# A change to a kernel

A Trainium2 kernel in raw Bass. Each change is traced through the code before it is run; then its result is given, and at the end why.

## The inputs

From the reference program:

~~~python
D_MODEL = 1024
BATCH = 1
SEQ = 256
DEPTH = 1
GRID_W = 64
CTX_LEN = 256
RET_HEADS = 8
RET_QK_DIM = 128
RET_V_DIM = 256
RET_QK = RET_HEADS * RET_QK_DIM
RET_V = RET_HEADS * RET_V_DIM
RET_CHUNK = 128
ROPE_BASE = 10000.0
CONV_DIM = D_MODEL
CONV_WIDTH = 31
N_BRANCHES = 2
N_GROUPS = 4
EXPERTS_PER_GROUP = 8
N_EXPERTS = N_GROUPS * EXPERTS_PER_GROUP
EXPERT_TOP_K = 2
EXPERT_FF = 512
LN_EPS = 1e-5
ALPHA = (2.0 * DEPTH) ** 0.25
BETA = (8.0 * DEPTH) ** -0.25
Q_OFF = 0
K_OFF = Q_OFF + RET_QK
V_OFF = K_OFF + RET_QK
G_OFF = V_OFF + RET_V
GLU_OFF = G_OFF + RET_V
GATE_OFF = GLU_OFF + 2 * CONV_DIM
IN_COLS = GATE_OFF + N_BRANCHES * D_MODEL
DEPTH_2 = 2
N_MIXERS = 2
RMS_EPS = 1e-6
GMLP_EXPAND = 2
GMLP_WIDTH = GMLP_EXPAND * D_MODEL
GMLP_CHUNK = 128
GMLP_GROUPS = 8
GMLP_GROUP_WIDTH = GMLP_WIDTH // GMLP_GROUPS
HEAD_DIM = 64
HEADS_PER_GROUP = D_MODEL // HEAD_DIM
DILATED_GROUPS = ((128, 1), (512, 4), (2048, 16))
N_DIL_GROUPS = len(DILATED_GROUPS)
def setup_inputs(seed=0):
    out = dict(first_inputs(seed))
    for name, value in second_inputs(seed + 1).items():
        if name != "x":
            out[name + "_2"] = value
    return out
def setup_inputs(seed=0):
    import zlib
    import numpy as np
    out = dict(_drawn_inputs(seed))
    spreads = {}
    factors = {'b_ada': 5.249,
     'b_in': 8.0,
     'conv_dw_b': 8.0,
     'conv_ln_g': 26.051,
     'conv_ln_b': 49.476,
     'b_conv_out': 32.61,
     'b_mix_out': 21.913,
     'b_router_grp': 22.998,
     'b_router_exp': 28.041,
     'a_ln_b_2': 5.443,
     'ret_decay_fwd': 3.601,
     'ret_decay_bwd': 3.572,
     'ln1_b': 2.957,
     'ln2_b': 3.235}
    for name, (base, spread) in spreads.items():
        noise = np.random.default_rng([zlib.crc32(name.encode()), seed]).standard_normal(out[name].shape)
        drawn = base * np.exp(spread * noise) if base else spread * noise
        out[name] = __import__('jax').numpy.asarray(drawn.astype(out[name].dtype))
    for name, factor in factors.items():
        out[name] = (out[name] * factor).astype(out[name].dtype)
    return out
~~~

## The kernel

This version passes the check below. Parts that the changes do not touch are left out, as marked.

~~~python
from contextlib import ExitStack
import numpy as np
import concourse.bass as bass
from concourse import mybir
F32 = mybir.dt.float32
F32R = mybir.dt.float32r
ALU = mybir.AluOpType
ACT = mybir.ActivationFunctionType
AX_X = mybir.AxisListType.X
P = 128
T = 256
NT = T // P
D = 1024
KC = D // P
W = 512
HALF_K = 512
UC = HALF_K // P
H = 8
DK = 128
DV = 256
# ... lines 21 to 28 left out
HD = 64
DIL = 3
LN_EPS = 1e-5
RMS_EPS = 1e-6
ALPHA = 2.0 ** 0.25
RING = 6
ARENA = 53200 - RING * UC * W
FLAG_AT = 16512
RING_AT = FLAG_AT + 32
ARENA_AT = RING_AT + 4 * RING * UC * W
# ... lines 39 to 44 stand in the diff
VCOLS = [4, 5, 6, 7]
QCOLS = [0, 1]
GCOLS = [8, 9, 10, 11]
GATECOLS = [16, 17, 18, 19]
BCOLS = list(range(12)) + [12, 13, 14, 15, 18, 19, 16, 17]
BKIND = (["q", "q", "k", "k", "v", "v"] * 2) + ["q", "q", "k", "k", "z", "z", "v", "v"]
BGROUP = [0] * 6 + [1] * 6 + [2] * 8
BIDX = [0, 1] * 10
def attention_slots():
    after = {t: [] for t in range(20)}
    for g, first in ((0, 5), (1, 11), (2, 16)):
        for c in range(4):
            for stage, name in enumerate(("scores", "turn", "values")):
                t = first + c + stage
                late = t > 19 or (g == 2 and name == "values")
                after[19 if late else t].append(((3 + stage, c) if late else (2 - stage, c), name, g, c))
    return {t: [s[1:] for s in sorted(steps)] for t, steps in after.items()}
def build(nc, a, out):
    with ExitStack() as ctx:
        sems = {}
        def S(name):
            if name not in sems:
                sems[name] = ctx.enter_context(nc.semaphore(name))
            return sems[name]
        arena = nc.alloc_sbuf_tensor_at("arena", [P, ARENA], F32, offset=ARENA_AT)
        at = [0]
        def carve(*shape, on=None):
            n = int(np.prod(shape))
            o = at[0] if on is None else on
            if on is None:
                at[0] += n
                assert at[0] <= ARENA, at[0]
            v = arena[:, o:o + n]
            if len(shape) == 2:
                v = v.rearrange("p (a b) -> p a b", a=shape[0])
            if len(shape) == 3:
                v = v.rearrange("p (a b c) -> p a b c", a=shape[0], b=shape[1])
            if len(shape) == 4:
                v = v.rearrange("p (a b c d) -> p a b c d", a=shape[0], b=shape[1], c=shape[2])
            return v, o
        def single_pass(name, *shape, on=None):
            return nc.alloc_sbuf_tensor_at(name, [P] + list(shape), F32R, offset=RING_AT if on is None else ARENA_AT + 4 * on)
        ring = nc.alloc_sbuf_tensor_at("ring", [P, RING, UC, W], F32, offset=RING_AT)
        aux, _ = carve(AUXN, W)
        x, _ = carve(NT, D)
        XT, o_XT = carve(16, T)
        XT2, o_XT2 = carve(8, T)
# ... lines 92 to 100 left out
        consts, o_cn = carve(3 * NT * T + 2 * T + 2 * NT * P + 4 * NT * HD + DIL * 2 * P + P)
        small, o_sm = carve(836)
        conv, _ = carve(KC, T, on=o_ml)
        cz, _ = carve(NT, D, on=o_zp)
        mod_ctx, _ = carve(2048, on=o_S)
        z_tok, _ = carve(2, NT, W, on=o_S + 2048)
        roped, _ = carve(2, NT, W, on=o_XT2)
        o_lo, _ = carve(NT, 4 * DV, on=o_kc)
        o_hi, _ = carve(NT, 4 * DV, on=o_XT2)
        sg, _ = carve(NT, H * DV, on=o_vc)
        gates, _ = carve(NT, 2048, on=o_v)
        mod_tail, _ = carve(4096, on=o_S)
        u_lat, _ = carve(NT, D, on=o_v)
        u_ctx, _ = carve(NT, D, on=o_v + 2048)
        x_ctx, _ = carve(NT, D, on=o_vc)
        s_lat, _ = carve(KC, P, on=o_qT)
        s_ctx, _ = carve(KC, P, on=o_kT)
# ... lines 118 to 151 left out
        ps = ctx.enter_context(nc.psum_tensor("ps", [P, 8, W], F32))
        def pair(p):
            return ps[:, 2 * p:2 * p + 2, :]
        units = []
        first = {}
# ... lines 157 to 169 left out
        n_before = len(units)
        first["moe"] = n_before
        n_moe = 6 * NE
        units += [None] * n_moe
        stream("a", a["a_w_in_2"][0], [4, 5, 6, 7, 0, 1, 2, 3, 8, 9, 10, 11], 2)
# ... lines 175 to 180 stand in the diff
            w = a["w_exp_gate"] if kind == "gate" else a["w_exp_up"]
            return w[0, bass.ds(e, 1), HALF_K * j:HALF_K * (j + 1), :].rearrange("e (k p) c -> p (e k) c", p=P)
        def end_of(name, t, nk=2):
            return first[name] + (t + 1) * nk
# ... lines 185 to 187 left out
        def bring(key, vec, unit):
            row_of[key] = len(rows)
            rows.append(vec)
            row_after.setdefault(unit, []).append(len(rows) - 1)
        def vec(name, c, i=0):
            return a[name][i:i + 1, W * c:W * (c + 1)]
# ... lines 194 to 278 left out
        take("moe_y0", 2)
        take("moe_y1", 3)
        for c in range(2):
            bring(("ln2_g", c), vec("ln2_g", c), first["a"])
            bring(("ln2_b", c), vec("ln2_b", c), first["a"])
        for c in range(2):
            bring(("pre0", c), vec("norm_pre_2", c, 0), first["a"] + 5)
        for c in range(2):
            take_side(("aT", c))
        for t in range(8):
            take_main(("a", t))
        for c in range(4):
            bring(("a_ln_g", c), vec("a_ln_g_2", c), first["a"] + (8 if c < 2 else 14))
            bring(("a_ln_b", c), vec("a_ln_b_2", c), first["a"] + (8 if c < 2 else 14))
# ... lines 293 to 334 left out
        def freed(ins, key):
            ins.then_inc(S("pair_free%d" % plan[key][0]), 1)
        def buf(key):
            return pair(plan[key][0])
        def heads_T(t, tt):
            return slice(4 * t, 4 * t + 4), slice(P * tt, P * (tt + 1))
        free0 = o_XT2 + 2048
        b_qT, _ = carve(2, KC, T, on=o_XT)
        b_kT, _ = carve(2, KC, T, on=free0)
        b_v, _ = carve(NT, D, on=free0 + 4096)
# ... lines 345 to 354 stand in the diff
        b_q, _ = carve(NT, HEADS, on=o_sm + 288)
        a_v, _ = carve(NT, 2048, on=free0)
        a_u, _ = carve(NT, 2048, on=free0 + 4096)
        a_z, _ = carve(NT, 2048, on=free0 + 8192)
        a_ws, _ = carve(KC, P, on=free0 + 12288)
        a_wsT, _ = carve(KC, P, on=free0 + 13312)
# ... lines 361 to 367 stand in the diff
        he, _ = carve(FF, on=free0 + 1536)
        heT_hi = single_pass("heT_hi", FF // P, SLOTS, on=free0 + 2048)
        heT_lo = single_pass("heT_lo", FF // P, SLOTS, on=free0 + 11264)
        ye_hi = single_pass("ye_hi", D, on=free0 + 2560)
        ye_lo = single_pass("ye_lo", D, on=free0 + 5008)
        slot_weight, _ = carve(2, on=free0 + 14740)
        weighted, _ = carve(T, on=free0 + 14744)
        w_hi = single_pass("w_hi", HI, UC, W, on=free0 + 15000)
        w_lo = single_pass("w_lo", RING, UC, W)
        assert free0 + 15000 + HI * UC * W <= o_S
        sel, _ = carve(NT, SLOTS, on=free0 + 3584)
        selw, _ = carve(NT, SLOTS, on=free0 + 3840)
        selT = single_pass("selT", T, on=free0 + 4096)
        iota, _ = carve(T, on=free0 + 4352)
        before, _ = carve(P, on=free0 + 4608)
        ones, _ = carve(P, on=free0 + 4736)
        hits, _ = carve(NT, NE, on=free0 + 4864)
        slot_of, _ = carve(NT, NE, on=free0 + 4928)
        most, _ = carve(2, on=free0 + 4992)
        flag_f = arena[0:1, free0 + 5000:free0 + 5001]
        comb, _ = carve(NT, NE, on=free0 + 6144)
        rt, o_rt = carve(1024, on=free0 + 6300)
        h_tok, _ = carve(NT, D, on=free0 + 8192)
        assert free0 + 8192 + 2048 <= o_v + 4096
        norm_eps = [LN_EPS] * H + [LN_EPS, LN_EPS, LN_EPS, RMS_EPS, LN_EPS, RMS_EPS, RMS_EPS, RMS_EPS]
        OFF = {"": 0, "_b": NE}
        MOE_NORM = H + 2
        block = ctx.enter_context(nc.Block())
        @block.sync
        def _(sp):
# ... lines 398 to 404 left out
            sp.dma_start(lg[:, 0:H], a["ret_decay_fwd"].broadcast_to([P, H])).then_inc(S("load_df"), 16)
            sp.dma_start(lg[:, H:2 * H], a["ret_decay_bwd"].broadcast_to([P, H])).then_inc(S("load_db"), 16)
# ... lines 407 to 414 stand in the diff
                        sp.wait_ge(S("row_used"), r - AUXN + 1)
                    sp.dma_start(aux[:, r % AUXN, :], rows[r].broadcast_to([P, W])).then_inc(S("row_full%d" % (r % AUXN)), 16)
            for n in range(n_before):
                unit(n, units[n])
                rows_for(n)
                if n == n_before - 1:
                    sp.wait_ge(S("unit_done"), end_of("conv", 1))
# ... lines 422 to 433 left out
            def expert_units(r, e0, base, shift):
                for j, kind in enumerate(("gate", "gate", "up", "up", "down", "down")):
                    n = base + j
                    if shift is None:
                        wait = n - RING + 1
                    else:
                        wait = shift * 6 + (n - RING + 1)
                    sp.wait_ge(S("unit_done" + r), wait)
                    sp.dma_start(ring[:, n % RING], moe_src(kind, e0, j % 2)).then_inc(S("w_full%d%s" % (n % RING, r)), 16)
# ... lines 443 to 446 left out
            with sp.If(more > 0):
                sp.wait_ge(S("unit_done"), n_before + n_moe)
                for j, kind in enumerate(("gate", "gate", "up", "up", "down", "down")):
                    sp.dma_start(ring[:, j], moe_src(kind, 0, j % 2)).then_inc(S("w_full%d_b" % j), 16)
# ... lines 451 to 453 left out
            for n in range(n_before + n_moe, len(units)):
                if n == first["a"]:
                    sp.wait_ge(S("unit_done"), n)
# ... lines 457 to 465 left out
        def _(pe):
            def claim(key):
                p, k = plan[key]
                if k > 1:
                    pe.wait_ge(S("pair_free%d" % p), k - 1)
                return pair(p)
            def weights(n):
                pe.wait_ge(S("w_full%d" % (n % RING)), 16 * (n // RING + 1))
                return ring[:, n % RING]
            def gemm(name, t, key, lhs, nk=2, moving=NT):
                o = claim(key)
                for j in range(nk):
                    n = first[name] + nk * t + j
                    w = weights(n)
                    for tt in range(moving):
# ... lines 481 to 486 stand in the diff
            def xt2(k, tt):
                return XT2[:, k, P * tt:P * (tt + 1)]
            def turn(key, src, sem, value=1):
                o = claim(key)
                for tt in range(NT):
                    for j in range(4):
                        mm = pe.transpose(o[:, tt, P * j:P * (j + 1)], src(tt, j), ident)
                mm.then_inc(S(sem), 1)
# ... lines 495 to 501 left out
            for k in range(KC):
                mm = pe.transpose(o[:, 1, 32 * k:32 * (k + 1)], rows32[:, P * k:P * (k + 1)], ident[0:32, 0:32])
            mm.then_inc(S("rows_turned"), 1)
# ... lines 505 to 507 left out
            for s in range(2):
                pe.wait_ge(S("u_ready"), s + 1)
                src = (u_lat, u_ctx)[s]
# ... lines 511 to 523 left out
            def gemm_both(name, t):
                for s in range(2):
                    o = claim("%s_%s%d" % (name, ("lat", "ctx")[s], t))
                    for j in range(2):
                        n = first[name] + 2 * t + j
                        w = weights(n)
                        for tt in range(NT):
                            for c in range(UC):
                                mm = pe.matmul(o[:, tt, :], XT[:, 8 * s + UC * j + c, P * tt:P * (tt + 1)], w[:, c, :],
                                               start=(j == 0 and c == 0), stop=(j == 1 and c == UC - 1))
                        if s == 1:
                            mm.then_inc(S("unit_done"), 1)
                    if s == 0:
                        mm.then_inc(S("lat_done"), 1)
# ... lines 538 to 552 left out
            for i in range(4):
                o = claim(("S", i))
                for h in (2 * i, 2 * i + 1):
                    pe.wait_ge(S("k_decayed"), h + 1)
                    kd = tmp[:, h % 2, :].rearrange("p (t d n) -> p t d n", t=NT, d=2)
                    for d in range(2):
                        for tt in range(NT):
                            mm = pe.matmul(o[:, h % 2, DV * d:DV * (d + 1)], kd[:, tt, d, :],
# ... lines 561 to 565 left out
            def ret_scores(i):
                o = claim(("sc", i))
                for h in (2 * i, 2 * i + 1):
                    for mt in range(NT):
                        mm = pe.matmul(o[:, h % 2, T * mt:T * (mt + 1)], kT[:, h, P * mt:P * (mt + 1)], qT[:, h, :],
                                       start=True, stop=True)
                mm.then_inc(S("ret_scored"), 1)
            def ret_values(i):
                o = claim(("av", i))
                for h in (2 * i, 2 * i + 1):
                    pe.wait_ge(S("ret_masked"), h + 1)
                    A = tmp[:, h % 2, :].rearrange("p (m n) -> p m n", m=NT)
                    Q = tmp[:, 4 + h % 2, :].rearrange("p (d n) -> p d n", d=2)
                    for nt in range(NT):
# ... lines 580 to 582 left out
                        for d in range(2):
                            mm = pe.matmul(o[:, h % 2, DV * nt:DV * (nt + 1)], Q[:, d, P * nt:P * (nt + 1)],
# ... lines 585 to 632 left out
            for tt in range(NT):
                for k in range(KC):
                    mm = pe.matmul(o[:, tt, 0:36], xt2(k, tt), wr[:, k, :], start=(k == 0), stop=(k == KC - 1))
# ... lines 636 to 645 left out
            def wide_product(bank, lhs_hi, lhs_lo, n, base, e, r, begin, end):
# ... lines 647 to 655 left out
                for c in range(UC):
                    mm = pe.matmul(ps[:, bank, :], lhs_hi(c), w_lo[:, (base + n) % RING, c, :], start=False, stop=(end and c == UC - 1))
# ... lines 658 to 660 left out
            def gather(half, e, r):
                for k in range(4):
                    for tt in range(NT):
                        mm = pe.matmul(ps[:, (2, 0)[half], P * k:P * (k + 1)],
# ... lines 665 to 667 left out
            def turn_selection(r):
                for tt in range(NT):
                    mm = pe.transpose(ps[:, 3, P * tt:P * (tt + 1)], selw[:, tt, :], ident)
                mm.then_inc(S("sel_turned"), 1)
            def scatter(begin, r):
                for tt in range(NT):
                    for j in range(2):
                        pe.matmul(y[tt][:, j, :], selT[:, P * tt:P * (tt + 1)], ye_hi[:, W * j:W * (j + 1)],
                                  start=begin, stop=False, skip_group_check=True)
                        mm = pe.matmul(y[tt][:, j, :], selT[:, P * tt:P * (tt + 1)], ye_lo[:, W * j:W * (j + 1)],
                                       start=False, stop=False, skip_group_check=True)
                mm.then_inc(S("scattered"), 1)
            def expert(e, base, r, head, tail, begin):
# ... lines 681 to 697 left out
                for j in range(FF // P):
                    mm = pe.transpose(ps[:, 3, P * j:P * (j + 1)], he[:, P * j:P * (j + 1)], ident)
                mm.then_inc(S("h_turned"), 1)
# ... lines 701 to 733 left out
            pe.wait_ge(S("a_in_ready"), 1)
            for c in range(2):
                turn(("aT", c), lambda tt, j: h_tok[:, tt, W * c + P * j:W * c + P * (j + 1)], "aT_turned")
# ... lines 737 to 743 stand in the diff
                o = claim(("wsT", c))
                for j in range(4):
                    mm = pe.transpose(o[:, 0, P * j:P * (j + 1)], a_ws[:, 4 * c + j, :], ident)
                if c == 1:
                    mm = pe.transpose(o[:, 1, 0:KC], a_bsr, ident[0:KC, 0:KC])
                mm.then_inc(S("wsT_turned"), 1)
            pe.wait_ge(S("wsT_ready"), 2)
            pe.wait_ge(S("v_normed"), 1)
            for i in range(4):
                o = claim(("sv", i))
                for tt in range(NT):
                    for g in (2 * i, 2 * i + 1):
                        mm = pe.matmul(o[:, tt, 256 * (g % 2):256 * (g % 2 + 1)], a_wsT[:, g, :],
# ... lines 757 to 770 stand in the diff
            for c in range(2):
# ... lines 772 to 778 stand in the diff
                    turn(("bqk", t - 1), lambda tt, j: b_rope[:, (n_rope - 1) % 2, tt, P * j:P * (j + 1)], "b_turned")
                for act, g, c in slots[t]:
                    if act == "scores":
                        if c == 0:
                            for key in [("bqk", tq) for tq in range(20) if BKIND[tq] in "qk" and BGROUP[tq] == g]:
                                pair_evacuated(pe, key)
                        for i in range(2):
                            o = claim((act, g, c, i))
                            for hh in range(2):
                                h = 4 * c + 2 * i + hh
                                r = slice(HD * (h % 2), HD * (h % 2) + HD)
                                for tt in range(NT):
                                    n = P * (tt + 1)
                                    mm = pe.matmul(o[:, hh, P * tt:P * tt + n], b_qT[r, g % 2, h // 2, P * tt:P * (tt + 1)],
                                                   b_kT[r, g % 2, h // 2, 0:n], start=True, stop=True)
                            mm.then_inc(S("b_scored"), 1)
                    elif act == "turn":
                        pe.wait_ge(S("b_probs"), 4 * (4 * g + c) + 4)
                        for i in range(2):
                            o = claim((act, g, c, i))
                            for hh in range(2):
                                for s in range(3):
                                    mm = pe.transpose(o[:, hh, P * s:P * (s + 1)], b_p[:, 2 * i + hh, P * s:P * (s + 1)], ident)
                            mm.then_inc(S("b_p_turned"), 1)
                    else:
                        for i in range(2):
                            pair_evacuated(pe, ("turn", g, c, i))
                        if c == 0:
                            for tv in range(20):
                                if BKIND[tv] == "v" and BGROUP[tv] == g:
                                    pair_evacuated(pe, ("b", tv))
# ... lines 810 to 816 stand in the diff
                            mm = pe.matmul(o[:, 1, HD * hh:HD * (hh + 1)], pT[:, 2 * P:3 * P], b_v[:, 1, cols], start=False, stop=True)
                        mm.then_inc(S("b_valued"), 1)
            pe.wait_ge(S("b_o_ready"), 1)
            for c in range(2):
                turn(("oT", c), lambda tt, j: b_z[:, tt, W * c + P * j:W * c + P * (j + 1)], "oT_turned")
# ... lines 822 to 828 stand in the diff
            def link(ins):
                chain[0] += 1
# ... lines 831 to 833 left out
            def row_done(key=None):
                if key is None:
# ... lines 836 to 839 left out
            def free_pair(key):
                dve.sem_inc(S("pair_free%d" % plan[key][0]), 1)
# ... lines 842 to 845 left out
            def row_stats(src, width):
# ... lines 847 to 851 left out
                for tt in range(NT):
                    ins = dve.bn_aggr(mv[:, tt, :], stats[:, tt, 0:n, :])
                    if tt == 1:
                        norms[0] += 1
                        ins.then_inc(S("stats_ready"), 1)
# ... lines 857 to 883 left out
                dve.tensor_tensor(mv[:, :, 1], sq, mv[:, :, 1], ALU.add).then_inc(S("stats_ready"), 1)
# ... lines 885 to 933 left out
            for t in range(4):
# ... lines 935 to 937 left out
                for m, dst in enumerate((mod_lat, mod_ctx)):
                    if t < 2:
                        ins = dve.tensor_tensor(dst[:, W * t:W * (t + 1)], p_[:, m, :], row, ALU.add)
                    else:
                        ins = dve.scalar_tensor_tensor(dst[:, W * t:W * (t + 1)], p_[:, m, :], 1.0, row, ALU.add, ALU.add)
# ... lines 943 to 987 left out
            def rope_four(t, ready):
# ... lines 989 to 999 left out
                for tt in range(NT):
                    ins = dve.tensor_tensor(roped[:, t, tt, :], roped[:, t, tt, :], tmp[:, 2 + tt, :], ALU.add)
# ... lines 1002 to 1053 left out
            def mask_scores(i):
                dve.wait_ge(S("ret_scored"), i + 1)
                for h in (2 * i, 2 * i + 1):
# ... lines 1057 to 1059 left out
                    Q = tmp[:, 4 + h % 2, :].rearrange("p (d n) -> p d n", d=2)
# ... lines 1061 to 1065 left out
            def head_norm(i):
                o = buf(("av", i))
                for h in (2 * i, 2 * i + 1):
# ... lines 1069 to 1081 left out
                    dst = (o_lo, o_hi)[h // 4]
# ... lines 1083 to 1120 left out
            for t in range(8):
                row = row_ready(dve, ("ada_tail", t))
                dve.wait_ge(S("unit_done"), end_of("ada_tail", t))
                src = buf(("ada_tail", t))[:, 0, :]
                dst = mod_tail[:, W * t:W * (t + 1)]
# ... lines 1126 to 1135 left out
            for t in range(2):
# ... lines 1137 to 1144 left out
                ins = dve.tensor_tensor(v, v, gates[:, :, W * t:W * (t + 1)], ALU.add)
# ... lines 1146 to 1269 left out
            def output_left(e, j, base, r):
                dve.wait_ge(S("ye_hi"), (e + OFF[r]) * 2 + (j + 1))
                half = slice(W * j, W * (j + 1))
                dve.scalar_tensor_tensor(ye_lo[:, half], ps[:, 1 + j, :], slot_weight[:, 0:1], ye_hi[:, half].bitcast(F32),
                                         ALU.mult, ALU.subtract).then_inc(S("ye_lo"), 1)
            def expert(e, base, r, rd, tail):
# ... lines 1276 to 1279 left out
                dve.wait_ge(S("unit_done" + r), e * 6 + (base + 3))
                dve.tensor_scalar(selT[:, :], ps[:, 3, 0:T], 0.0, None, ALU.is_gt).then_inc(S("selT"), 1)
                dve.wait_ge(S("silu"), (e + OFF[r]) + 1)
                dve.wait_ge(S("unit_done" + r), e * 6 + (base + 4))
# ... lines 1284 to 1287 left out
                dve.tensor_tensor(heT_lo[:, :, :], four_chunks(3), heT_hi[:, :, :].bitcast(F32), ALU.subtract).then_inc(S("hT_lo"), 1)
# ... lines 1289 to 1321 left out
            row_stats(lambda tt: x[:, tt, :], D)
            apply_norm(lambda tt: x[:, tt, :], lambda tt: x[:, tt, :])
            for c in range(2):
# ... lines 1325 to 1330 stand in the diff
            apply_norm(lambda tt: a_v[:, tt, :], lambda tt: a_v[:, tt, :])
            for c in range(4):
# ... lines 1333 to 1335 left out
            for c in range(2):
                dve.wait_ge(S("wsT_turned"), c + 1)
                o = buf(("wsT", c))
                ins = dve.tensor_tensor(a_wsT[:, 4 * c:4 * c + 4, :], o[:, 0, :].rearrange("p (g t) -> p g t", g=4),
# ... lines 1340 to 1346 left out
            for i in range(4):
                pair_evacuated(dve, ("a", 4 + i))
                dve.wait_ge(S("sv_done"), i + 1)
                o = buf(("sv", i))
# ... lines 1351 to 1354 left out
                free_pair(("sv", i))
            for t in range(4):
# ... lines 1357 to 1362 stand in the diff
            link(dve.tensor_tensor(x, x, y2, ALU.add))
# ... lines 1364 to 1369 stand in the diff
            for t in range(20):
                if BKIND[t] in "qk":
                    tab = 0 if BKIND[t] == "q" else 1
                    dve.wait_ge(S("unit_done"), end_of("b", t))
                    raw = buf(("b", t))
# ... lines 1375 to 1378 left out
                    dst = b_rope[:, n_rope % 2]
# ... lines 1380 to 1390 left out
                    dve.tensor_tensor(dst, dst, b_t2, ALU.add).then_inc(S("b_roped"), 1)
                    n_rope += 1
                for act, g, c in slots[t]:
# ... lines 1394 to 1415 left out
                    elif act == "values":
                        dve.wait_ge(S("b_valued"), 4 * g + c + 1)
# ... lines 1418 to 1425 left out
            for g in range(DIL):
                ins = dve.tensor_tensor(b_e[:, g], b_q, b_nm[:, g], ALU.subtract)
# ... lines 1428 to 1447 left out
            one(dve.tensor_tensor(acc[0], acc[0], acc[1], ALU.add))
            one(dve.tensor_tensor(acc[0], acc[0], acc[2], ALU.add))
# ... lines 1450 to 1455 stand in the diff
            dve.tensor_tensor(x, x, y2, ALU.add).then_inc(S("out_ready"), 1)
        @block.gpsimd
        def _(pool):
            pool.memset(minus_half, -0.5).then_inc(S("half_set"), 1)
            pool.wait_ge(S("half_set"), 1)
            def norm_powers(first_norm, last_norm):
                for n in range(first_norm, last_norm):
                    pool.wait_ge(S("stats_ready"), n + 1)
                    pool.tensor_scalar(ms, mv[:, :, 1], norm_eps[n], None, ALU.add).then_inc(S("eps_added"), 1)
                    pool.wait_ge(S("eps_added"), n + 1)
                    pool.tensor_tensor(rstd, ms, minus_half, ALU.pow).then_inc(S("rstd_ready"), 1)
            def remainders(base, r):
                with pool.Fori(0, NE) as e:
                    for j, n in enumerate(POOL_UNITS):
                        pool.wait_ge(S("hi_ready"), (e + OFF[r]) * 6 + (n + 1))
                        pool.tensor_tensor(w_lo[:, (base + n) % RING], ring[:, (base + n) % RING], w_hi[:, n % HI].bitcast(F32), ALU.subtract).then_inc(S("pool_lo"), 1)
            norm_powers(0, MOE_NORM)
            remainders(n_before, "")
            pool.wait_ge(S("flag_set"), 1)
# ... lines 1475 to 1481 stand in the diff
                src = buf(key) if view is None else view(buf(key))
                freed(act.activation(dst, src, func), key)
            def chunks(dstT, c, o=0):
                return dstT[:, o + 4 * c:o + 4 * c + 4, :].rearrange("p k (t n) -> p t k n", t=NT)
            def four(p_):
                return p_.rearrange("p t (k n) -> p t k n", k=4)
            act.wait_ge(S("rows_turned"), 1)
            act.activation(sT, buf("turn_rows")[:, 0, 0:16], ACT.Silu).then_inc(S("silu_c"), 1)
            act.activation(cwT, buf("turn_rows")[:, 1, 0:256].rearrange("p (k n) -> p k n", k=KC), ACT.Copy).then_inc(S("pair_free2"), 1)
# ... lines 1491 to 1518 left out
            def decays(h):
                if h >= 2:
                    act.wait_ge(S("ret_summed"), h - 1)
                Q = tmp[:, 4 + h % 2, :].rearrange("p (d n) -> p d n", d=2)
# ... lines 1523 to 1562 left out
            def leading(n, e, base, r, start=False):
                m = base + n
                if not start:
                    act.wait_ge(S("unit_done" + r), e * 6 + (m - HI + 1))
                act.wait_ge(S("w_full%d%s" % (m % RING, r)), e * 16 + 16 * (m // RING + 1))
                act.activation(w_hi[:, n % HI], ring[:, m % RING], ACT.Copy).then_inc(S("hi_ready"), 1)
            def gathered(e, r):
                act.wait_ge(S("gathered0"), (e + OFF[r]) + 1)
                act.activation(xe_hi[:, 0:4, :], ps[:, 2, :].rearrange("p (k s) -> p k s", k=4), ACT.Copy).then_inc(S("xe_hi0"), 1)
            def output(e, j, base, r):
                act.wait_ge(S("unit_done" + r), e * 6 + (base + 5 + j))
                act.activation(ye_hi[:, W * j:W * (j + 1)], ps[:, 1 + j, :], ACT.Copy, scale=slot_weight[:, 0:1]).then_inc(S("ye_hi"), 1)
            def expert(e, base, r, head, tail):
                leading(3, e, base, r)
                act.wait_ge(S("unit_done" + r), e * 6 + (base + 2))
# ... lines 1578 to 1581 left out
                act.activation(weighted, ps[:, 3, 0:T], ACT.Copy, accum_out=slot_weight[:, 0:1]).then_inc(S("slot_weight"), 1)
# ... lines 1583 to 1587 left out
                act.activation(heT_hi[:, :, :], ps[:, 3, :].rearrange("p (k s) -> p k s", k=4), ACT.Copy).then_inc(S("hT"), 1)
# ... lines 1589 to 1603 left out
                expert(NE - 1, base, r, False, True)
            experts(n_before, "")
            act.wait_ge(S("flag_set"), 1)
# ... lines 1607 to 1633 stand in the diff
                        if g:
                            act.wait_ge(S("b_valued"), 4 * (g - 1) + 2 * BIDX[t] + 2)
                        dst = b_v[:, :, W * BIDX[t]:W * (BIDX[t] + 1)]
                        freed(act.activation(dst, buf(("b", t)), ACT.Copy), ("b", t))
                    else:
                        freed(act.activation(b_z[:, :, W * BIDX[t]:W * (BIDX[t] + 1)], buf(("b", t)), ACT.Silu), ("b", t))
                if t and BKIND[t - 1] in "qk":
                    n_rope += 1
                    act.wait_ge(S("b_turned"), n_rope)
                    dst = (b_qT, b_kT)[BKIND[t - 1] == "k"][:, BGROUP[t - 1] % 2]
                    evacuate(("bqk", t - 1), chunks(dst, BIDX[t - 1]), four)
                for what, g, c in slots[t]:
                    if what == "turn":
                        n = 4 * g + c
                        for i in range(2):
# ... lines 1649 to 1655 stand in the diff
                            act.wait_ge(S("b_maxed"), 4 * (4 * g + c) + hh + 1)
                            for tt in range(NT):
                                r = slice(P * tt, P * tt + P * (tt + 1))
                                ins = act.activation(b_p[:, hh, r], b_p[:, hh, r], ACT.Exp, bias=b_nm[:, g, tt, h:h + 1],
# ... lines 1660 to 1671 stand in the diff
    f = np.float32
    tok = np.arange(T)
    m = (np.arange(P)[:, None] + P * np.arange(NT)[None, :])[:, :, None]
# ... lines 1675 to 1721 left out
~~~

## The check

Each version is built for the chip and then run in the instruction-level simulator with its race detector on. The run must end, and the outputs must be finite and agree with the reference within bounds. A version can fail by a data race, a semaphore race, a deadlock, NaN or inf, wrong values, a read of memory that it has not written, or a refusal by the build. The simulator fills memory that was never written with NaN and refuses most reads of bytes that still belong to an earlier tile.

## Change 1, to the kernel above

~~~diff
--- before.py
+++ after.py
@@ -39,6 +39,7 @@
 HI = 3
 POOL_UNITS = (2, 4)
 DVE_UNITS = (0, 1, 3, 5)
+RING2 = 4
 AUXN = 4
 GLU = [12, 14, 13, 15]
 KCOLS = [2, 3]
@@ -175,6 +176,10 @@
         stream("a_out", a["a_w_out_2"][0], range(2), 4)
         stream("b", a["b_w_in_2"][0], BCOLS, 2)
         stream("b_out", a["b_w_out_2"][0], range(2), 2)
+        slots_of, fills = [], []
+        for n in range(len(units)):
+            slots_of.append(n % RING if n < first["a"] else (n - first["a"]) % RING2)
+            fills.append(slots_of.count(slots_of[n]))
         def moe_src(kind, e, j):
             if kind == "down":
                 return a["w_exp_down"][0, bass.ds(e, 1), :, W * j:W * (j + 1)].rearrange("e (k p) c -> p (e k) c", p=P)
@@ -345,10 +350,9 @@
         b_acc, _ = carve(DIL, NT, HEADS, HD, on=free0 + 6144)
         b_z, _ = carve(NT, D, on=free0 + 12288)
         b_p, _ = carve(4, 384, on=free0 + 14336)
-        b_pT, _ = carve(4, 4, 384, on=free0 + 15872)
-        b_t2, _ = carve(NT, W, on=free0 + 22016)
-        b_rope, _ = carve(2, NT, W, on=free0 + 23040)
-        assert free0 + 25088 <= o_cn
+        b_pT, _ = carve(2, 4, 384, on=free0 + 15872)
+        b_t2, _ = carve(NT, W, on=free0 + 18944)
+        b_rope, _ = carve(2, NT, W, on=free0 + 19968)
         b_nm, _ = carve(DIL, NT, HEADS, on=o_sm)
         b_s, _ = carve(DIL, NT, HEADS, on=o_sm + 96)
         b_e, _ = carve(DIL, NT, HEADS, on=o_sm + 192)
@@ -361,7 +365,16 @@
         a_tri, _ = carve(P, on=free0 + 14336)
         a_bs, _ = carve(KC, on=free0 + 14336 + P)
         a_bsr = arena[0:KC, free0 + 14600:free0 + 14600 + P]
-        y2, _ = carve(NT, D, on=free0 + 21744)
+        y2, _ = carve(NT, D, on=free0 + 6144)
+        xt2_hi = single_pass("xt2_hi", KC, T, on=o_XT2)
+        xt2_lo = single_pass("xt2_lo", KC, T, on=free0 + 22016)
+        yt_hi = single_pass("yt_hi", 16, T, on=o_XT)
+        yt_lo = single_pass("yt_lo", 16, T, on=free0)
+        ot_hi = single_pass("ot_hi", KC, T, on=o_XT)
+        ot_lo = single_pass("ot_lo", KC, T, on=o_XT + KC * T)
+        w_hi2 = [single_pass("w_hi2_%d" % i, UC, W, on=(RING2 + i - RING) * UC * W) for i in range(2)]
+        w_hi2.append(single_pass("w_hi2_2", UC, W, on=free0 + 24064))
+        w_lo2 = single_pass("w_lo2", RING2, UC, W)
         xe_hi = single_pass("xe_hi", KC, SLOTS, on=free0)
         xe_lo = single_pass("xe_lo", KC, SLOTS, on=free0 + 10240)
         sge, _ = carve(FF, on=free0 + 1024)
@@ -407,8 +420,9 @@
             sp.dma_start(pos, a["c_pos"]).then_inc(S("load_pos"), 16)
             def unit(n, src):
                 if n >= RING:
-                    sp.wait_ge(S("unit_done"), n - RING + 1)
-                sp.dma_start(ring[:, n % RING], src.rearrange("(k p) c -> p k c", p=P)).then_inc(S("w_full%d" % (n % RING)), 16)
+                    sp.wait_ge(S("unit_done"), n - RING + 1 if n < first["a"] else max(first["a"], n - RING2 + 1))
+                k = slots_of[n]
+                sp.dma_start(ring[:, k], src.rearrange("(k p) c -> p k c", p=P)).then_inc(S("w_full%d" % k), 16)
             def rows_for(n):
                 for r in row_after.get(n, []):
                     if r >= AUXN:
@@ -481,6 +495,24 @@
                         for c in range(UC):
                             mm = pe.matmul(o[:, tt, :], lhs(UC * j + c, tt), w[:, c, :],
                                            start=(j == 0 and c == 0), stop=(j == nk - 1 and c == UC - 1))
+                    mm.then_inc(S("unit_done"), 1)
+            def gemm_parts(name, t, key, hi, lo, nk=2):
+                o = claim(key)
+                for j in range(nk):
+                    m = first[name] + nk * t + j - first["a"]
+                    w = w_hi2[m % HI]
+                    pe.wait_ge(S("w_hi_full"), m + 1)
+                    for tt in range(NT):
+                        for c in range(UC):
+                            x_ = slice(P * tt, P * (tt + 1))
+                            pe.matmul(o[:, tt, :], hi[:, UC * j + c, x_], w[:, c, :], start=(j == 0 and c == 0), stop=False)
+                            pe.matmul(o[:, tt, :], lo[:, UC * j + c, x_], w[:, c, :], start=False, stop=False)
+                    pe.wait_ge(S("w_lo_full"), m + 1)
+                    for tt in range(NT):
+                        for c in range(UC):
+                            x_ = slice(P * tt, P * (tt + 1))
+                            mm = pe.matmul(o[:, tt, :], hi[:, UC * j + c, x_], w_lo2[:, m % RING2, c, :],
+                                           start=False, stop=(j == nk - 1 and c == UC - 1))
                     mm.then_inc(S("unit_done"), 1)
             def xt(k, tt):
                 return XT[:, k, P * tt:P * (tt + 1)]
@@ -737,7 +769,7 @@
             for c in range(2):
                 pair_evacuated(pe, ("aT", c))
             for t in range(8):
-                gemm("a", t, ("a", t), xt2)
+                gemm_parts("a", t, ("a", t), xt2_hi, xt2_lo)
             pe.wait_ge(S("load_ws"), 16)
             pe.wait_ge(S("load_bs"), 16)
             for c in range(2):
@@ -757,14 +789,14 @@
                                        a_v[:, tt, 256 * g:256 * (g + 1)], start=True, stop=True)
                 mm.then_inc(S("sv_done"), 1)
             for t in range(8, 12):
-                gemm("a", t, ("a", t), xt2)
+                gemm_parts("a", t, ("a", t), xt2_hi, xt2_lo)
             for c in range(4):
                 pe.wait_ge(S("y_gated"), c + 1)
                 turn(("yT", c), lambda tt, j: a_z[:, tt, W * c + P * j:W * c + P * (j + 1)], "yT_turned")
             for c in range(4):
                 pair_evacuated(pe, ("yT", c))
             for t in range(2):
-                gemm("a_out", t, ("a_out", t), xt, nk=4)
+                gemm_parts("a_out", t, ("a_out", t), yt_hi, yt_lo, nk=4)
             pe.wait_ge(S("b_in_ready"), 1)
             for c in range(2):
                 turn(("bT", c), lambda tt, j: y2[:, tt, W * c + P * j:W * c + P * (j + 1)], "bT_turned")
@@ -772,7 +804,7 @@
                 pair_evacuated(pe, ("bT", c))
             n_rope = 0
             for t in range(20):
-                gemm("b", t, ("b", t), xt2)
+                gemm_parts("b", t, ("b", t), xt2_hi, xt2_lo)
                 if t and BKIND[t - 1] in "qk":
                     n_rope += 1
                     pe.wait_ge(S("b_roped"), n_rope)
@@ -810,7 +842,7 @@
                         o = claim((act, g, c))
                         for hh in range(4):
                             h = 4 * c + hh
-                            pT = b_pT[:, c, hh, :]
+                            pT = b_pT[:, c % 2, hh, :]
                             cols = slice(HD * h, HD * (h + 1))
                             pe.matmul(o[:, 0, HD * hh:HD * (hh + 1)], pT[:, 0:P], b_v[:, 0, cols], start=True, stop=True)
                             pe.matmul(o[:, 1, HD * hh:HD * (hh + 1)], pT[:, P:2 * P], b_v[:, 0, cols], start=True, stop=False)
@@ -822,7 +854,7 @@
             for c in range(2):
                 pair_evacuated(pe, ("oT", c))
             for t in range(2):
-                gemm("b_out", t, ("b_out", t), xt)
+                gemm_parts("b_out", t, ("b_out", t), ot_hi, ot_lo)
         @block.vector
         def _(dve):
             chain = [0]
@@ -1325,6 +1357,14 @@
                 gain_bias(x, "ln2_g", "ln2_b", c)
             rms(x, h_tok, None, "pre0")
             dve.sem_inc(S("a_in_ready"), 1)
+            def rest_part(name, c, hi, lo):
+                dve.wait_ge(S(name + "_hi"), c + 1)
+                def part(v):
+                    return v[:, 4 * c:4 * c + 4, :].rearrange("p k (t n) -> p t k n", t=NT)
+                src = buf((name, c)).rearrange("p t (k n) -> p t k n", k=4)
+                freed(dve.tensor_tensor(part(lo), src, part(hi).bitcast(F32), ALU.subtract), (name, c))
+            for c in range(2):
+                rest_part("aT", c, xt2_hi, xt2_lo)
             for t in range(4):
                 pair_evacuated(dve, ("a", t))
             row_stats(lambda tt: a_v[:, tt, :], 2048)
@@ -1357,6 +1397,8 @@
                 pair_evacuated(dve, ("a", 8 + t))
                 v = a_z[:, :, W * t:W * (t + 1)]
                 dve.tensor_tensor(v, v, a_u[:, :, W * t:W * (t + 1)], ALU.mult).then_inc(S("y_gated"), 1)
+            for c in range(4):
+                rest_part("yT", c, yt_hi, yt_lo)
             for t in range(2):
                 pair_evacuated(dve, ("a_out", t))
             rms(y2, y2, None, "post0")
@@ -1364,6 +1406,8 @@
             settle()
             rms(x, y2, None, "pre1")
             dve.sem_inc(S("b_in_ready"), 1)
+            for c in range(2):
+                rest_part("bT", c, xt2_hi, xt2_lo)
             dve.wait_ge(S("load_c_rope2"), 16)
             dve.wait_ge(S("load_c_mask"), 16)
             n_rope = 0
@@ -1450,6 +1494,8 @@
             for t in (16, 17):
                 pair_evacuated(dve, ("b", t))
             dve.tensor_tensor(b_z, b_z, acc[0], ALU.mult).then_inc(S("b_o_ready"), 1)
+            for c in range(2):
+                rest_part("oT", c, ot_hi, ot_lo)
             for t in range(2):
                 pair_evacuated(dve, ("b_out", t))
             rms(y2, y2, None, "post1")
@@ -1475,7 +1521,17 @@
             more = pool.value_load(flag[0:1, 0:1], min_val=0, max_val=1)
             with pool.If(more > 0):
                 remainders(0, "_b")
-            norm_powers(MOE_NORM, len(norm_eps))
+            def remainders_to(end):
+                for n in range(first["a"] + left[0], end):
+                    m = n - first["a"]
+                    pool.wait_ge(S("w_hi_full"), m + 1)
+                    pool.tensor_tensor(w_lo2[:, m % RING2], ring[:, m % RING2], w_hi2[m % HI][:, :, :].bitcast(F32), ALU.subtract).then_inc(S("w_lo_full"), 1)
+                left[0] = end - first["a"]
+            left = [0]
+            for n, end in ((0, first["a"] + 1), (1, first["a"] + 11), (2, first["b"] + 1),
+                           (3, first["b"] + 2), (4, len(units)), (5, len(units))):
+                norm_powers(MOE_NORM + n, MOE_NORM + n + 1)
+                remainders_to(end)
         @block.scalar
         def _(act):
             def evacuate(key, dst, view=None, func=ACT.Copy):
@@ -1607,27 +1663,44 @@
             more = act.value_load(flag[0:1, 0:1], min_val=0, max_val=1)
             with act.If(more > 0):
                 experts(0, "_b")
-            for c in range(2):
-                act.wait_ge(S("aT_turned"), c + 1)
-                evacuate(("aT", c), chunks(XT2, c), four)
+            led = [first["a"]]
+            def leading_to(done):
+                while led[0] < min(done + HI, len(units)):
+                    n = led[0]
+                    m = n - first["a"]
+                    if m >= HI:
+                        act.wait_ge(S("unit_done"), n - HI + 1)
+                    elif m == HI - 1:
+                        act.wait_ge(S("stats_ready"), MOE_NORM + 1)
+                    act.wait_ge(S("w_full%d" % slots_of[n]), 16 * fills[n])
+                    act.activation(w_hi2[m % HI][:, :, :], ring[:, slots_of[n]], ACT.Copy).then_inc(S("w_hi_full"), 1)
+                    led[0] += 1
+            def lead_part(name, c, dst):
+                act.wait_ge(S(name + "_turned"), c + 1)
+                act.activation(chunks(dst, c), four(buf((name, c))), ACT.Copy).then_inc(S(name + "_hi"), 1)
+            leading_to(first["a"])
+            for c in range(2):
+                lead_part("aT", c, xt2_hi)
             for t in range(12):
+                leading_to(end_of("a", t) - 1)
                 act.wait_ge(S("unit_done"), end_of("a", t))
                 dst = (a_v, a_u, a_z)[t // 4][:, :, W * (t % 4):W * (t % 4 + 1)]
                 freed(act.activation(dst, buf(("a", t)), ACT.Gelu if t < 8 else ACT.Silu), ("a", t))
             for c in range(4):
-                act.wait_ge(S("yT_turned"), c + 1)
-                evacuate(("yT", c), chunks(XT, c), four)
+                lead_part("yT", c, yt_hi)
             def evac_y(key, ready):
                 freed(act.activation(y2[:, :, W * key[1]:W * (key[1] + 1)], buf(key), ACT.Copy), key)
             for t in range(2):
+                leading_to(end_of("a_out", t, 4) - 1)
                 act.wait_ge(S("unit_done"), end_of("a_out", t, 4))
                 evac_y(("a_out", t), None)
-            for c in range(2):
-                act.wait_ge(S("bT_turned"), c + 1)
-                evacuate(("bT", c), chunks(XT2, c), four)
+            leading_to(first["b"])
+            for c in range(2):
+                lead_part("bT", c, xt2_hi)
             n_rope = 0
             for t in range(20):
                 g = BGROUP[t]
+                leading_to(end_of("b", t) - 1)
                 if BKIND[t] in "vz":
                     act.wait_ge(S("unit_done"), end_of("b", t))
                     if BKIND[t] == "v":
@@ -1649,7 +1722,7 @@
                             act.wait_ge(S("b_p_turned"), 2 * n + i + 1)
                             if g:
                                 act.wait_ge(S("b_valued"), 4 * (g - 1) + c + 1)
-                            freed(act.activation(b_pT[:, c, 2 * i:2 * i + 2, :], buf(("turn", g, c, i))[:, :, 0:384], ACT.Copy), ("turn", g, c, i))
+                            freed(act.activation(b_pT[:, c % 2, 2 * i:2 * i + 2, :], buf(("turn", g, c, i))[:, :, 0:384], ACT.Copy), ("turn", g, c, i))
                     elif what == "scores":
                         for hh in range(4):
                             h = 4 * c + hh
@@ -1660,12 +1733,13 @@
                                                      accum_out=b_s[:, g, tt, h:h + 1])
                                 if tt == 1:
                                     ins.then_inc(S("b_probs"), 1)
+            leading_to(first["b_out"])
             act.wait_ge(S("b_ediff"), 1)
             act.activation(b_e, b_e, ACT.Exp).then_inc(S("b_eexp"), 1)
             for c in range(2):
-                act.wait_ge(S("oT_turned"), c + 1)
-                evacuate(("oT", c), chunks(XT, c), four)
+                lead_part("oT", c, ot_hi)
             for t in range(2):
+                leading_to(end_of("b_out", t) - 1)
                 act.wait_ge(S("unit_done"), end_of("b_out", t))
                 evac_y(("b_out", t), None)
 def tables():
~~~

### Trace

1. Hunks in order.
- RING2 = 4 is added.
- `slots_of`/`fills` give each unit a ring slot and a fill count.
- b_pT shrinks from 4 to 2 blocks, b_t2 and b_rope move down, and the assert against o_cn goes.
- y2 moves to free0+6144. xt2, yt and ot get hi/lo halves; w_hi2 (three) and w_lo2 (on the ring) are new.
- SP `unit` uses 4 slots from first["a"] on.
- `gemm_parts` replaces `gemm` for a, a_out, b and b_out.
- PE reads `b_pT[:, c % 2, hh, :]`.
- DVE gains `rest_part` at four places.
- Pool interleaves `norm_powers` with `remainders_to`.
- ACT gains `leading_to` and `lead_part`, and writes `b_pT[:, c % 2, ...]`.

2. Do ring slots and w_full counts agree? Units below first["a"] use n % 6. From first["a"] on, m % 4. `fills` counts every earlier fill of that slot, so `16 * fills[n]` is the true total. SP waits max(first["a"], n-3): m=4 waits for one finished unit, and m=0..3 for all of MoE. Old users of slots 4 and 5 are finished by then. Closed.

3. w_hi2[0] and [1] use `on` = -4096 and -2048, which is ring slots 4 and 5, unused by m % 4. w_lo2 aliases ring slots 0..3, so Pool subtracts in place, after w_hi_full and hence after ACT's read. PE waits w_hi_full m+1, then w_lo_full m+1. ACT rewrites w_hi2[m % 3] after unit_done n-2, when unit m-3 is done. Pool reads w_hi2 before w_lo_full, which PE needs before unit_done. Closed.

4. Can Pool or ACT deadlock? Pool does norm 10, m=0, norm 11, m=1..10, norm 12, m=11..32, norm 13, m=33, norm 14, the rest, norm 15. At t=3 ACT leads m=9 on seven finished units, then evacuates a3. m=10 needs eight, which is t=0..3 done, so norm 12 is reachable. In a_out t=1, `leading_to` reaches m=33 on 31 units, whose products are already fed. m=34 needs 32, the end of a_out, and PE has that without it. ACT's m=2 waits stats_ready 11, which DVE raises before any a product. No cycle.

5. Do the split operands hold? `lead_part` copies PSUM to hi and raises _hi; `rest_part` waits for it, subtracts and frees the pair. One free per key, and ACT and DVE are not on the bank together. PE's pair_evacuated therefore covers both halves. Each tensor_tensor has one PSUM input, and Pool's operands are all SBUF. Legal.

6. Do the moved bytes collide? y2 covers free0+6144..8192, the upper half of a_u. Its write follows a_out, which follows four y_gated. b_acc shares it later, after bT was turned; b_out's y2 follows the read of acc[0]. yt_lo lies on a_v, and DVE has waited sv_done 4 before it writes. ot_hi and ot_lo cover b_qT after the last scores. b_pT 15872..18944, b_t2 to 19968, b_rope to 22016, xt2_lo to 24064, w_hi2_2 to 26112: disjoint.

7. What of o_cn without the assert? The arena is 53200-12288 = 40912 columns. aux 2048, x 2048, XT 4096 and XT2 2048 give free0 = 10240. consts is 1536+512+512+512+768+128 = 3968 and small is 836, so o_cn is at most 36108. w_hi2_2 ends at 36352, so it enters consts by at least 244 columns, and by at most 1024 since the old assert put o_cn at 35328 or more. Which table stands first in consts, and whether it is still needed, is in left-out lines. The overlap is real; its harm is not shown.

8. b_pT block reuse: is values(c) read before turn(c+2) overwrites it? For g=0, first=5, values 0 is at t=7 and turn 2 at t=8. ACT waits b_p_turned from turn 2, and the Trainium skill's TensorE page says matmuls complete in program order, so values 0 is over. g=1 has the same spacing at t=13 and 14. Across groups, g=0 values 2 is at t=9 and g=1 turn 0 at t=12. These hold.

9. g=2, first=16, differs. `late = t > 19 or (g == 2 and name == "values")` sends all four values to 19 with key (5, c). Turn 0 is at 17, turn 1 at 18, turn 2 at 19 with key (1,2), scores 3 key (2,3), and turn 3 (stage time 20) becomes key (4,3). slots[19] is thus turn 2, scores 3, turn 3, values 0, 1, 2, 3. ACT writes b_pT block 0 for c=0, block 1 for c=1, block 0 again for c=2 and block 1 again for c=3, all issued with no values in between.

10. Does a wait save it? ACT's only consumer wait is `4 * (g - 1) + c + 1`: for g=2, c=2 that is 7, met by group 1. Nothing asks for group 2's values, and asking would meet PE's later issue order anyway. With four blocks no block was written twice within the group; with two, both are.

11. Race or settled order? PE's turn 3 waits b_probs 4*11+4 = 48. ACT raises the last of those in scores 3, after turn 2's copies on its FIFO queue. So c=2's write into block 0 is finished before PE reaches values 0: ordered, and heads 0..3 of group 2 are multiplied by the probabilities of heads 8..11. Finite, and wrong on every schedule.

12. Block 1: ACT's c=3 copies against PE's values 1. values 1 waits only turn 1's evacuation and its own pair claim. If the claim for values 1 stands on turn 3's second pair, as two alternating side pairs would give, it is ordered behind the copies; otherwise it races. The plan for these keys is left out. Heads 4..7 are wrong in the ordered case.

13. Weighing. Slots, weight halves and Pool/ACT order close. The consts overlap is open. The certain fault is b_pT halved while group 2's values are deferred to t=19: block 0 is overwritten in settled order before its read. A race on block 1 is possible but depends on unseen pair planning. Those eight heads feed b_o, b_out and a normalised residual, so the error should be large. The forecast is wrong values, with a data race as the alternative.

Verdict before the run: it gives wrong values (chance of passing: 4 in 100).

### Result

The version deadlocked.

~~~text
DeadlockException: Deadlock detected!
simulate(): machine quiescent with 20 timeline(s) still parked — deadlock:
  core 0 I-2984: parked on SemWait { wait: SyncWait { sync_type: semaphore, id: 201, ant_name: Some("a_in_ready"), wait_mode: sem_ge_imm, wait_value: Some(1), wait_reg: None }, receive_overhead_ns: 12 }
  core 0 I-468: parked on SemWait { wait: SyncWait { sync_type: semaphore, id: 131, ant_name: Some("unit_done"), wait_mode: sem_ge_imm, wait_value: Some(273), wait_reg: None }, receive_overhead_ns: 0 }
  core 0 I-7069: parked on SemWait { wait: SyncWait { sync_type: semaphore, id: 109, ant_name: Some("row_full0"), wait_mode: sem_ge_imm, wait_value: Some(208), wait_reg: None }, receive_overhead_ns: 7 }
  core 0 I-7879: parked on SemWait { wait: SyncWait { sync_type: semaphore, id: 203, ant_name: Some("w_hi_full"), wait_mode: sem_ge_imm, wait_value: Some(4), wait_reg: None }, receive_overhead_ns: 35 }
[cut]
~~~

## Trying a fix

Pool waits `w_hi_full` 4, so norm 11 is over and DVE is past ln2. Its `row_full0` 208, the thirteenth fill of slot 0, is then likely a `pre0` row. PE waits `a_in_ready`, raised only after that norm. SP waits `unit_done` 273, which fits m=4 with `first["a"]` 272. `pre0` is brought at `first["a"] + 5`, behind m=4; with RING that unit asked only for 272, but RING2 asks for 273, PE's first product: a cycle. Each row must keep its old `unit_done` gate, so `bring` moves rows from `first["a"]` on RING - RING2 units earlier; this covers every later row too, left-out calls included. Separately, step 9's overwritten b_pT stands: group 2's values 0 and 1 must precede turns 2 and 3.

~~~diff
--- before.py
+++ after.py
@@ -59,5 +59,5 @@
                 t = first + c + stage
                 late = t > 19 or (g == 2 and name == "values")
-                after[19 if late else t].append(((3 + stage, c) if late else (2 - stage, c), name, g, c))
+                after[19 if late else t].append(((3 + stage, c) if late and (stage < 2 or c > 1) else (2 - stage, c), name, g, c))
     return {t: [s[1:] for s in sorted(steps)] for t, steps in after.items()}
 def build(nc, a, out):
@@ -194,5 +194,6 @@
             row_of[key] = len(rows)
             rows.append(vec)
-            row_after.setdefault(unit, []).append(len(rows) - 1)
+            early = unit if unit < first["a"] else max(first["a"], unit - RING + RING2)
+            row_after.setdefault(early, []).append(len(rows) - 1)
         def vec(name, c, i=0):
             return a[name][i:i + 1, W * c:W * (c + 1)]
~~~

`pre0` now follows m=3, whose gate is 272, so `a_in_ready` can rise. The last a_ln rows follow m=12; their `row_used` needs norm 12, and Pool needs only m=10 for that. Slot 19 becomes values 0, values 1, turn 2, scores 3, turn 3, values 2, values 3, so each b_pT block is read before reuse. Risks are the left-out pair plan, assumed to follow `slots`, left-out loads, and the consts overlap. A pass is somewhat likelier than not. Chance of passing: 66 in 100.

The patched version passed the check.

The pass confirms that the build now ends with right values and no race. The patched version was not run on a chip. The two hunks ran only together, so neither the need for the b_pT hunk nor the sufficiency of the row shift alone is shown by a run.

"with RING that unit asked only for 272" holds for m=5; m=4 asked for 271. "Each row must" is too wide: of the printed rows, only `pre0` needed it. The patch cures the fault, but values 1 need precede turn 3 only, not turn 2.

## Why change 1 failed

The rule comes from the waits in SP's `unit`: a row that a product needs may follow only loads that can be issued before that product ends. With six slots the last such place was first["a"]+5, where `pre0` stood; with four it is first["a"]+3.

The debugging page of the Trainium skill lists unsatisfiable semaphore waits as a cause of hangs, so a chip would hang too; this was not run.

The trace in hindsight. Step 4 went wrong with "No cycle": it followed Pool, ACT and PE but not SP's row loads, and took `a_in_ready` as reachable. Step 2 had even computed that m=4 "waits for one finished unit". Setting that beside the unchanged `first["a"] + 5` and `rms(x, h_tok, None, "pre0")` before `dve.sem_inc(S("a_in_ready"), 1)` would have shown the cycle.

Steps 9 to 11 hold by the code for block 0, but that fault was not run by itself, since the deadlock comes first. The patched version does not have it: its slot 19 puts values 0 and 1 ahead of turn 2. ACT's printed wait still asks only for group 1's values; the order comes from `b_p_turned`, which PE raises after them. Step 13 repeated the miss of step 4 in "Slots, weight halves and Pool/ACT order close", and so ranked the b_pT fault first.

To carry over. When a ring of load slots shrinks, recompute which consumer each load waits for, and check that everything that consumer needs from the same queue, small rows queued behind later loads included, is issued before that wait.
